# A change to a kernel

A Trainium2 kernel in raw Bass for eight cores. Each change is traced through the code before it is run; then its result is given, and at the end why.

## The reference

~~~python
import math
import jax, jax.numpy as jnp
from jax import lax
import numpy as np
D_MODEL = 1024
BATCH = 8
SEQ = 2048
DEPTH = 1
HEAD_DIM = 64
HEADS_PER_GROUP = 8
ATTN_GROUPS = ((128, 1), (512, 4), (2048, 16))
N_ATTN_GROUPS = len(ATTN_GROUPS)
ATTN_WIDTH = HEADS_PER_GROUP * HEAD_DIM
Q_BLOCK = 128
ROPE_THETA = 500000.0
ROPE_DIMS = HEAD_DIM // 4
GMLP_WIDTH = 512
GMLP_GROUPS = 8
GMLP_GROUP_DIM = GMLP_WIDTH // GMLP_GROUPS
CHUNK = 128
EPS = 1e-6
QKV_COLS = N_ATTN_GROUPS * 3 * ATTN_WIDTH
OFF_GATE_A = QKV_COLS
OFF_Z_B = OFF_GATE_A + ATTN_WIDTH
OFF_GATE_B = OFF_Z_B + 2 * GMLP_WIDTH
OFF_MERGE_A = OFF_GATE_B + GMLP_WIDTH
OFF_MERGE_B = OFF_MERGE_A + D_MODEL
IN_COLS = OFF_MERGE_B + D_MODEL
kernel_name = "hybrid_dilated_attn_gmlp_block"
def rms_norm(x, g):
    xf = x.astype(jnp.float32)
    y = xf * lax.rsqrt(jnp.mean(xf * xf, axis=-1, keepdims=True) + EPS)
    return (y * g.astype(jnp.float32)).astype(x.dtype)
def layer_norm(x, g, b):
    xf = x.astype(jnp.float32)
    mu = jnp.mean(xf, axis=-1, keepdims=True)
    var = jnp.mean(jnp.square(xf - mu), axis=-1, keepdims=True)
    y = (xf - mu) * lax.rsqrt(var + EPS) * g.astype(jnp.float32) + b.astype(jnp.float32)
    return y.astype(x.dtype)
def partial_rope(x, positions):
    half = ROPE_DIMS // 2
    freqs = ROPE_THETA ** (-jnp.arange(0, ROPE_DIMS, 2, dtype=jnp.float32) / ROPE_DIMS)
    ang = positions.astype(jnp.float32)[..., None] * freqs
    cos = jnp.cos(ang)[:, :, None, :]
    sin = jnp.sin(ang)[:, :, None, :]
    xf = x.astype(jnp.float32)
    x1 = xf[..., :half]
    x2 = xf[..., half:ROPE_DIMS]
    rot = jnp.concatenate([x1 * cos - x2 * sin, x2 * cos + x1 * sin, xf[..., ROPE_DIMS:]], axis=-1)
    return rot.astype(x.dtype)
def dilated_window_attention(q, k, v, window, dilation):
    B, S, H, E = q.shape
    n_back = window // dilation
    L = S // dilation
    n_blk = -(-L // Q_BLOCK)
    Lp = n_blk * Q_BLOCK
    kb_len = Q_BLOCK + n_back
    qr = q.astype(jnp.float32).reshape(B, L, dilation, H, E)
    kr = k.astype(jnp.float32).reshape(B, L, dilation, H, E)
    vr = v.astype(jnp.float32).reshape(B, L, dilation, H, E)
    qp = jnp.pad(qr, ((0, 0), (0, Lp - L), (0, 0), (0, 0), (0, 0)))
    qb = qp.reshape(B, n_blk, Q_BLOCK, dilation, H, E)
    pad_k = ((0, 0), (n_back, Lp - L), (0, 0), (0, 0), (0, 0))
    kp = jnp.pad(kr, pad_k)
    vp = jnp.pad(vr, pad_k)
    idx = (jnp.arange(n_blk) * Q_BLOCK)[:, None] + jnp.arange(kb_len)[None, :]
    kb = kp[:, idx]
    vb = vp[:, idx]
    s = jnp.einsum('bnqrhe,bnkrhe->brhnqk', qb, kb) * (1.0 / math.sqrt(E))
    qq = jnp.arange(Q_BLOCK)[:, None]
    kk = jnp.arange(kb_len)[None, :]
    blk = jnp.arange(n_blk)[:, None, None]
    diff = qq + n_back - kk
    key_m = blk * Q_BLOCK - n_back + kk
    valid = (diff >= 0) & (diff <= n_back) & (key_m >= 0)
    s = jnp.where(valid, s, -jnp.inf)
    m = jnp.max(s, axis=-1, keepdims=True)
    p = jnp.exp(s - m)
    den = jnp.sum(p, axis=-1)
    lse = m[..., 0] + jnp.log(den)
    o = jnp.einsum('brhnqk,bnkrhe->bnqrhe', p, vb)
    o = o / jnp.transpose(den, (0, 3, 4, 1, 2))[..., None]
    o = o.reshape(B, Lp, dilation, H, E)[:, :L].reshape(B, S, H, E)
    lse = jnp.transpose(lse, (0, 3, 4, 1, 2)).reshape(B, Lp, dilation, H)[:, :L].reshape(B, S, H)
    return o, lse
def setup_inputs(seed: int = 0) -> dict:
    key = jax.random.key(seed)
    ks = jax.random.split(key, 16)
    D = D_MODEL
    f32 = jnp.float32
    x = jax.random.normal(ks[0], (BATCH, SEQ, D), f32)
    c = jax.random.normal(ks[1], (BATCH, D), f32)
    offs = jax.random.randint(ks[2], (BATCH, 1), 0, 1024, dtype=jnp.int32)
    positions = offs + jnp.arange(SEQ, dtype=jnp.int32)[None, :]
    norm_g = 1.0 + 0.02 * jax.random.normal(ks[3], (D,), f32)
    w_ada = 0.2 * jax.random.normal(ks[4], (D, 3 * D), f32) * D ** -0.5
    b_ada = 0.02 * jax.random.normal(ks[5], (3 * D,), f32)
    w_in = jax.random.normal(ks[6], (D, IN_COLS), f32) * D ** -0.5
    q_norm_g = 1.0 + 0.02 * jax.random.normal(ks[7], (N_ATTN_GROUPS, HEAD_DIM), f32)
    k_norm_g = 1.0 + 0.02 * jax.random.normal(ks[8], (N_ATTN_GROUPS, HEAD_DIM), f32)
    sgu_ln_g = 1.0 + 0.02 * jax.random.normal(ks[9], (GMLP_WIDTH,), f32)
    sgu_ln_b = 0.02 * jax.random.normal(ks[10], (GMLP_WIDTH,), f32)
    w_spatial = 0.5 * jax.random.normal(ks[11], (GMLP_GROUPS, CHUNK, CHUNK), f32) * CHUNK ** -0.5
    b_spatial = 1.0 + 0.02 * jax.random.normal(ks[12], (GMLP_GROUPS, CHUNK), f32)
    w_branch_a = jax.random.normal(ks[13], (ATTN_WIDTH, D), f32) * ATTN_WIDTH ** -0.5
    w_branch_b = jax.random.normal(ks[14], (GMLP_WIDTH, D), f32) * GMLP_WIDTH ** -0.5
    w_out = jax.random.normal(ks[15], (D, D), f32) * D ** -0.5
    return {"x": x, "c": c, "positions": positions, "norm_g": norm_g,
            "w_ada": w_ada, "b_ada": b_ada, "w_in": w_in,
            "q_norm_g": q_norm_g, "k_norm_g": k_norm_g,
            "sgu_ln_g": sgu_ln_g, "sgu_ln_b": sgu_ln_b,
            "w_spatial": w_spatial, "b_spatial": b_spatial,
            "w_branch_a": w_branch_a, "w_branch_b": w_branch_b, "w_out": w_out}
def reference(x, c, positions, norm_g, w_ada, b_ada, w_in, q_norm_g, k_norm_g,
              sgu_ln_g, sgu_ln_b, w_spatial, b_spatial, w_branch_a, w_branch_b, w_out):
    B, S, D = x.shape
    causal_chunk = jnp.tril(jnp.ones((CHUNK, CHUNK), dtype=bool))
    for layer in range(DEPTH):
        ada = jax.nn.silu(c) @ w_ada + b_ada
        shift, scale, gate = jnp.split(ada, 3, axis=-1)
        h = rms_norm(x, norm_g) * (1.0 + scale[:, None, :]) + shift[:, None, :]
        z = h @ w_in
        qkv = z[..., :QKV_COLS].reshape(B, S, N_ATTN_GROUPS, 3, HEADS_PER_GROUP, HEAD_DIM)
        outs, lses = [], []
        for g, (window, dilation) in enumerate(ATTN_GROUPS):
            q = partial_rope(rms_norm(qkv[:, :, g, 0], q_norm_g[g]), positions)
            k = partial_rope(rms_norm(qkv[:, :, g, 1], k_norm_g[g]), positions)
            v = qkv[:, :, g, 2]
            o, lse = dilated_window_attention(q, k, v, window, dilation)
            outs.append(o)
            lses.append(lse)
        o_all = jnp.stack(outs, axis=0)
        w_grp = jax.nn.softmax(jnp.stack(lses, axis=0), axis=0)
        attn = jnp.sum(w_grp[..., None] * o_all, axis=0).reshape(B, S, ATTN_WIDTH).astype(x.dtype)
        y_a = attn * jax.nn.silu(z[..., OFF_GATE_A:OFF_Z_B])
        uv = jax.nn.gelu(z[..., OFF_Z_B:OFF_GATE_B], approximate=False)
        u, v = jnp.split(uv, 2, axis=-1)
        v = layer_norm(v, sgu_ln_g, sgu_ln_b)
        n_chunks = S // CHUNK
        vc = v.reshape(B, n_chunks, CHUNK, GMLP_GROUPS, GMLP_GROUP_DIM)
        w_s = jnp.where(causal_chunk[None], w_spatial, 0.0)
        sv = jnp.einsum('gts,bnsgc->bntgc', w_s, vc) + b_spatial.T[None, None, :, :, None]
        y_b = u * sv.reshape(B, S, GMLP_WIDTH)
        y_b = y_b * jax.nn.silu(z[..., OFF_GATE_B:OFF_MERGE_A])
        merged = (jax.nn.sigmoid(z[..., OFF_MERGE_A:OFF_MERGE_B]) * (y_a @ w_branch_a)
                  + jax.nn.sigmoid(z[..., OFF_MERGE_B:IN_COLS]) * (y_b @ w_branch_b))
        out = merged @ w_out
        x = x + gate[:, None, :] * out
    return x
~~~

## The kernel

This version passes the check below. Parts that the changes do not touch are left out, as marked.

~~~python
import math
from contextlib import ExitStack
import numpy as np
import concourse.bass as bass
import concourse.mybir as mybir
from concourse.bass_utils import run_bass_kernel_spmd
F32 = mybir.dt.float32
BF16 = mybir.dt.bfloat16
I32 = mybir.dt.int32
AF = mybir.ActivationFunctionType
ALU = mybir.AluOpType
D = 1024
S = 2048
NT = 16
KC = 8
# ... lines 16 to 25 left out
class Prog:
# ... lines 27 to 42 left out
        for st, n in dims[1:]:
# ... lines 44 to 59 left out
    def op(self, eng, fn, r=(), w=(), slot=None, after=()):
# ... lines 61 to 81 left out
        if eng == "pe":
            need.pop("pe", None)
# ... lines 84 to 89 left out
        if slot is None:
            sk, inc = eng, 1
        else:
            sk, inc = "dma_" + slot, 16
# ... lines 94 to 96 left out
        if slot is None:
            s[eng] = val
        self.snap[(sk, val)] = s
        if slot is None and eng == "pe":
            self.know[eng][eng] = val
        self.ops[eng].append((waits, fn, sk, inc))
# ... lines 103 to 120 left out
def build_nc():
    nc = bass.Bass("TRN2", target_bir_lowering=False, dynamic_dma_scratch_size=8192)
    dt = nc.dram_tensor
    x_d = dt("x", [S, D], F32, kind="ExternalInput").ap()
# ... lines 125 to 128 left out
    wv_d = dt("w_v", [4, 128, 4096], F32, kind="ExternalInput").ap()
# ... lines 130 to 136 left out
    cst_d = dt("cst", [128, 1152], F32, kind="ExternalInput").ap()
# ... lines 138 to 140 left out
    P = Prog()
    CAP = 215 * 1024
    arena = nc.alloc_sbuf_tensor("arena", [128, CAP // 2], BF16).ap()
    ps = nc.alloc_psum_tensor("ps", [128, 4096], F32).ap()
    def mem(kb, shape, dtype, byte=0):
        es = 2 if dtype == BF16 else 4
        o = kb * 1024 + byte
        n = 1
        for s_ in shape:
            n *= s_
        assert o + n * es <= CAP
        v = arena[:, o // 2:(o + n * es) // 2]
        if dtype != BF16:
            v = v.bitcast(dtype)
        if len(shape) == 2:
            v = v.rearrange("p (a b) -> p a b", a=shape[0])
        elif len(shape) == 3:
            v = v.rearrange("p (a b c) -> p a b c", a=shape[0], b=shape[1])
        return v
    def bank(i, n=1):
        return ps[:, i * 512:(i + n) * 512]
    hT = mem(0, [KC, S], BF16)
    cst = mem(32, [1152], BF16)
    ident = cst[:, 0:128]
    ones64 = cst[:, 128:192]
    sel = (cst[:, 192:224], cst[:, 1120:1152])
    masks = cst[:, 224:1120].rearrange("p (j q) -> p j q", j=7)
    mD = cst[:, 224:352]
# ... lines 169 to 183 left out
    ssq = sm[:, 32:48]
    rstd = sm[:, 48:64]
# ... lines 186 to 188 left out
    bnst = sm[:, 80:176].rearrange("p (j k) -> p j k", j=16)
    mv = sm[:, 176:208].rearrange("p (j k) -> p j k", j=16)
    nwt = sm[:, 208:272].rearrange("p (j k) -> p j k", j=4)
    Ctab = mem(40, [1024], BF16)
    Stab = mem(42, [1024], BF16)
    lnb_t = mem(44, [512], BF16)
    V = [mem(46 + 16 * g, [16, 512], BF16) for g in range(3)]
    Tb = [mem(o, [2, S], BF16) for o in (110, 206, 198, 94, 102)]
# ... lines 197 to 202 stand in the diff
    rsb = [mem(164 + 4 * i, [1024], F32) for i in range(3)]
    pT = [mem(o, [2, 512], BF16) for o in (176, 178, 180, 36)]
    fin_t = [mem(o, [512], F32) for o in (182, 146)]
    fin_z = [mem(o, [512], F32) for o in (184, 148)]
    NRING = 6
    ring = [mem(186 + 2 * i, [KC, 128], BF16) for i in range(NRING)]
    bank_i = [0]
# ... lines 210 to 214 left out
    def c_qk(hp, g, role):
        return (hp * 3 + g) * 2 + role
    seq = [(hp, g) for hp in range(4) for g in range(3)]
    order = [c_qk(0, g, role) for g in range(3) for role in range(2)] + [c_qk(1, 0, role) for role in range(2)]
    for hp in range(4):
        if hp + 1 < 4:
            order += [c_qk(hp + 1, g, role) for g in (1, 2) for role in range(2)]
            order.append(24 + hp)
            if hp + 2 < 4:
                order += [c_qk(hp + 2, 0, role) for role in range(2)]
# ... lines 225 to 229 left out
    def w_load_upto(n, after=()):
        while wnext[0] < min(n, len(order)):
            i = wnext[0]
            s_ = i % NRING
            src = order[i]
            P.op("pool", lambda e, s_=s_, src=src: e.dma_start(out=ring[s_], in_=wch_d[src].rearrange("p (k c) -> p k c", k=KC)),
                 w=[ring[s_]], slot="ring%d" % s_, after=after)
            wslot[src] = s_
            wnext[0] += 1
    def ring_w(c, ahead):
        w_load_upto(order.index(c) + 1 + ahead)
        return ring[wslot[c]]
    def dense(b, w, toks):
        def fn(e):
            ins = None
            for kc in range(KC):
                ins = e.matmul(bank(b), w[:, kc, :], hT[:, kc, toks], start=(kc == 0), stop=(kc == KC - 1))
            return ins
        P.op("pe", fn, r=[w] + [hT[:, kc, toks] for kc in range(KC)], w=[bank(b)])
    def dense_tok(b, w, toks):
        def fn(e):
            ins = None
            for kc in range(KC):
                ins = e.matmul(bank(b), hT[:, kc, toks], w[:, kc, :], start=(kc == 0), stop=(kc == KC - 1))
            return ins
        P.op("pe", fn, r=[w] + [hT[:, kc, toks] for kc in range(KC)], w=[bank(b)])
    cbc = mem(106, [D], F32)
    posi = mem(78, [1024], I32)
    ang = mem(82, [1024], F32)
    kf = mem(86, [1024], F32)
# ... lines 260 to 266 stand in the diff
    wv0 = mem(126, [KC, 512], BF16)
    wv1 = mem(134, [KC, 512], BF16)
    wv2 = mem(142, [KC, 512], BF16)
    gst = [mem(o, [D], F32) for o in (138, 142, 146)]
    crow = mem(102, [D], F32)[0:1, :]
    ones_r = mem(182, [128], F32)[0:1, :]
    P.op("act", lambda e: e.dma_start(out=crow, in_=c_d), w=[crow], slot="crow")
    P.op("act", lambda e: e.dma_start(out=smalls, in_=smalls_d), w=[smalls], slot="smalls")
    def ada_load(i):
        b = adabuf[i % 6]
        if i == 0 or i == 7:
            for u in range(2):
                P.op("sp", lambda e, u=u: e.dma_start(out=b[:, u, :], in_=wada_d[:, 2 * i + u, :]), w=[b[:, u, :]], slot="ada%d_%d" % (i, u))
# ... lines 280 to 287 stand in the diff
             w=[wv0[:, k2, :]], slot="wv0_%d" % h, after=after)
    ada_load(0)
    ada_load(1)
    x_load(0)
    x_load(1)
    ada_load(2)
    x_load(2)
    x_load(3)
# ... lines 296 to 298 left out
    P.op("pool", lambda e: e.dma_start(out=cst[:, 0:224], in_=cst_d[:, 0:224]), w=[cst[:, 0:224]], slot="cst", after=[adabuf[0]])
# ... lines 300 to 302 left out
    def c_rows(e):
        ins = None
        for h in range(2):
            ins = e.matmul(bank(4 + h), ones_r, crow[:, h * 512:(h + 1) * 512], start=True, stop=True)
        return ins
# ... lines 308 to 312 left out
    def pos_load():
        for h in range(2):
            P.op("sp", lambda e, h=h: e.dma_start(out=posi[64 * h:64 * h + 64, :], in_=pos_d[h:h + 1, :].partition_broadcast(64)),
                 w=[posi[64 * h:64 * h + 64, :]], slot="pos%d" % h)
    tab_ops = [
        lambda: P.op("dve", lambda e: e.tensor_copy(out=ang, in_=posi), r=[posi], w=[ang]),
        lambda: P.op("dve", lambda e: e.tensor_scalar(out=kf, in0=ang, scalar1=frq_lo, scalar2=None, op0=ALU.mult), r=[ang, smalls], w=[kf]),
        lambda: P.op("dve", lambda e: e.scalar_tensor_tensor(out=ang, in0=ang, scalar=frq_hi, in1=kf, op0=ALU.mult, op1=ALU.add),
                     r=[ang, kf, smalls], w=[ang])]
    for yy, offs in ((yS, 0.5), (yC, 0.75)):
        tab_ops += [
            lambda yy=yy, offs=offs: P.op("dve", lambda e: e.tensor_scalar(out=yy, in0=ang, scalar1=INV_HI, scalar2=offs, op0=ALU.mult, op1=ALU.add),
                                          r=[ang], w=[yy]),
            lambda yy=yy: P.op("dve", lambda e: e.scalar_tensor_tensor(out=yy, in0=ang, scalar=INV_LO, in1=yy, op0=ALU.mult, op1=ALU.add),
# ... lines 327 to 332 left out
    def sin_ops():
        P.op("act", lambda e: e.activation(out=Stab, in_=yS, func=AF.Sin, scale=sin_sc, bias=sin_bi), r=[yS, smalls], w=[Stab])
        P.op("act", lambda e: e.activation(out=Ctab, in_=yC, func=AF.Sin, scale=cos_sc, bias=cos_bi), r=[yC, smalls], w=[Ctab])
    def ada_piece(i):
        b = adabuf[i % 6]
        for u in range(2):
            j = 2 * i + u
            P.op("dve", lambda e, u=u, j=j: e.scalar_tensor_tensor(out=b[:, u, :], in0=b[:, u, :], scalar=1.0, in1=cbc, op0=ALU.mult,
                                                                   op1=ALU.mult, accum_out=ada[:, j:j + 1]),
                 r=[b[:, u, :], cbc], w=[b[:, u, :], ada[:, j:j + 1]])
        j = 2 * i
        P.op("dve", lambda e, j=j: e.tensor_tensor(out=ada[:, j:j + 2], in0=ada[:, j:j + 2], in1=adab[:, j:j + 2], op=ALU.add),
             r=[ada[:, j:j + 2], smalls], w=[ada[:, j:j + 2]])
        P.op("dve", lambda e, j=j, i=i: e.scalar_tensor_tensor(out=Acol[:, i:i + 1], in0=ada[:, j + 1:j + 2], scalar=1.0,
                                                               in1=normg[:, i:i + 1], op0=ALU.add, op1=ALU.mult),
# ... lines 348 to 366 stand in the diff
                ins = None
                for u in range(2):
                    for k2 in range(2):
                        kc = 2 * b + k2
                        o = b * 512 + k2 * 256 + u * 128
                        ins = e.matmul(ps[:, o:o + 128], xn[(2 * pr + u) % 4][:, kc * 128:(kc + 1) * 128], ident, start=True, stop=True)
                return ins
            P.op("pe", fn, r=[xn[(2 * pr) % 4], xn[(2 * pr + 1) % 4], ident], w=[bank(b)])
    def x_evac(pr):
        tk = slice(pr * 256, pr * 256 + 256)
        for b in range(4):
            on_act = (b == 3) or (b == 1 and pr % 2 == 1)
            for k2 in range(2):
                kc = 2 * b + k2
                src = ps[:, b * 512 + k2 * 256:b * 512 + k2 * 256 + 256]
                sh = ada[:, 2 * kc:2 * kc + 1]
                sc = Acol[:, kc:kc + 1]
                dst = hT[:, kc, tk]
                if on_act:
                    P.op("act", lambda e, dst=dst, src=src, sh=sh, sc=sc: e.activation(out=dst, in_=src, func=AF.Identity, bias=sh, scale=sc),
                         r=[src, sh, sc], w=[dst])
                else:
                    P.op("dve", lambda e, dst=dst, src=src, sh=sh, sc=sc: e.tensor_scalar(out=dst, in0=src, scalar1=sc, scalar2=sh,
                                                                                         op0=ALU.mult, op1=ALU.add),
                         r=[src, sh, sc], w=[dst])
# ... lines 392 to 396 left out
    def x_mod(kc):
        v = hT[:, kc, 0:512]
        P.op("dve", lambda e: e.tensor_scalar(out=v, in0=v, scalar1=Acol[:, kc:kc + 1], scalar2=ada[:, 2 * kc:2 * kc + 1], op0=ALU.mult, op1=ALU.add),
             r=[v, Acol[:, kc:kc + 1], ada[:, 2 * kc:2 * kc + 1]], w=[v])
    later = []
    def emit(blk):
        n = len(later)
        blk()
        todo = later[:n]
        del later[:n]
        for f in todo:
            f()
    def run_later():
        while later:
            later.pop(0)()
    def tok_slice(g, blk):
        d = DIL[g]
        nb = 16 // d
        r, n = blk // nb, blk % nb
        st = 128 * n * d + r
        return slice(st, st + 127 * d + 1, d)
    wv_t = (wv0, wv1, wv2)
    v_i = [0]
    def v_block(g, blk):
        b = nextbank()
        dense_tok(b, wv_t[g], tok_slice(g, blk))
        v_i[0] += 1
        if v_i[0] % 2:
            P.op("act", lambda e: e.copy(out=V[g][:, blk, :], in_=bank(b)), r=[bank(b)], w=[V[g][:, blk, :]])
        else:
            P.op("dve", lambda e: e.tensor_copy(out=V[g][:, blk, :], in_=bank(b)), r=[bank(b)], w=[V[g][:, blk, :]])
    def proj_block(k, tb, role):
        hp, g = seq[k]
        T = Tb[k % 5]
        b = nextbank()
        ts_ = slice(tb * 512, tb * 512 + 512)
# ... lines 433 to 439 stand in the diff
            later.append(lambda: later.append(nsteps[k]["stats"]))
    def proj_blocks(k):
        return [lambda tb=tb, role=role: proj_block(k, tb, role) for tb in range(4) for role in range(2)]
    prog = {"stats": 0, "gather": 0, "rope": 0, "final": 0, "load": 0}
    rs_loads = []
    def loads():
        while prog["load"] < 4 * prog["stats"] and prog["load"] - prog["final"] < 3:
            rs_loads[prog["load"] // 4](prog["load"] % 4)
            prog["load"] += 1
    def norm_steps(k):
        hp, g = seq[k]
        T = Tb[k % 5]
# ... lines 452 to 455 left out
        def gather(h):
            for role in range(2):
                p0 = 64 * h + 32 * role
                src = T[48:80, role, h * 1024:(h + 1) * 1024]
                P.op("sp", lambda e, p0=p0, src=src: e.dma_start(out=Rt[p0:p0 + 32, :], in_=src),
                     r=[src], w=[Rt[p0:p0 + 32, :]], slot="rg%d_%d" % (k % 2, 2 * h + role))
        def stats():
            b = nextbank()
            def fn(e):
# ... lines 465 to 474 stand in the diff
            P.op("pool", lambda e: e.dma_start(out=scr, in_=rows), r=[stat], w=[skey], slot="scr%d" % (k % 2))
        pieces = [(0, 0), (1, 0), (0, 1), (1, 1)]
        def rs_load(i):
            role, h = pieces[i]
            buf = rsb[(4 * k + i) % 3]
            for e_ in range(2):
                dst = buf[64 * e_:64 * e_ + 64, :].rearrange("p (t n) -> p t n", t=2)
                src = scr_v[role, h, e_].partition_broadcast(64)
                P.op("pool", lambda e, dst=dst, src=src: e.dma_start(out=dst, in_=src), r=[skey], w=[dst], slot="rsb%d_%d" % ((4 * k + i) % 3, e_))
        def rope_a():
            P.op("dve", lambda e: e.tensor_scalar(out=Rt, in0=Rt, scalar1=gR[:, g:g + 1], scalar2=None, op0=ALU.mult),
# ... lines 486 to 488 left out
        def rope_b():
            P.op("dve", lambda e: e.tensor_tensor(out=Rt, in0=Rt, in1=Ctab, op=ALU.mult), r=[Rt, Ctab], w=[Rt])
            P.op("dve", lambda e: e.tensor_tensor(out=Rp, in0=Rp, in1=Stab, op=ALU.mult), r=[Rp, Stab], w=[Rp])
            P.op("dve", lambda e: e.tensor_tensor(out=Rt, in0=Rt, in1=Rp, op=ALU.add), r=[Rt, Rp], w=[Rt])
            for h in range(2):
                for role in range(2):
                    p0 = 64 * h + 32 * role
                    dst = T[48:80, role, h * 1024:(h + 1) * 1024]
                    P.op("sp", lambda e, p0=p0, dst=dst: e.dma_start(out=dst, in_=Rt[p0:p0 + 32, :]),
                         r=[Rt[p0:p0 + 32, :]], w=[dst], slot="rw%d" % (2 * h + role))
        def final(i):
            role, h = pieces[i]
            buf = rsb[(4 * k + i) % 3]
            t_ = T[:, role, h * 1024:(h + 1) * 1024]
            gc = gfin[:, 2 * g + role:2 * g + role + 1]
            P.op("dve", lambda e: e.scalar_tensor_tensor(out=t_, in0=t_, scalar=gc, in1=buf, op0=ALU.mult, op1=ALU.mult),
                 r=[t_, buf, smalls], w=[t_])
        def s1():
            assert prog["stats"] == k
            stats()
            rs_loads.append(rs_load)
# ... lines 510 to 523 stand in the diff
            final(i)
            prog["final"] += 1
            loads()
        return dict(gather=gather_half, stats=s1, rope=rope, final=[lambda i=i: fin_(i) for i in range(4)])
    nsteps = [norm_steps(k) for k in range(12)]
    unit_ctr = [0]
    fin_done = set()
    fin2 = []
    def att_units(hp, strided):
        qgroups = []
        if not strided:
            for i in range(4):
                subs = []
                for n in range(4):
                    blk = 4 * i + n
                    cols = slice(128 * n, 128 * n + 128)
                    if blk > 0:
                        subs.append((0, blk - 1, blk, cols, 1))
                    subs.append((0, blk, blk, cols, 0))
# ... lines 543 to 555 left out
        for qi, subs in qgroups:
            units = [subs[i:i + 4] for i in range(0, len(subs), 4)]
            for ui, un in enumerate(units):
                pt = pT[unit_ctr[0] % 4]
                unit_ctr[0] += 1
                first, last = ui == 0, ui == len(units) - 1
# ... lines 562 to 565 left out
                def S_stage(un=un, pt=pt, nj=nj, Ts=Ts):
                    def fn(e):
                        ins = None
                        for j, (g, kb, qb, _c, _t) in enumerate(un):
                            T = Ts[j]
                            for e_ in range(2):
                                rows = slice(64 * e_, 64 * e_ + 64)
                                ins = e.matmul(sS[:, e_, j, :], T[rows, 1, tok_slice(g, kb)], T[rows, 0, tok_slice(g, qb)], start=True, stop=True)
                        return ins
# ... lines 575 to 577 left out
                    P.op("pe", fn, r=rd, w=[bank(0, 2)])
                    n = nj * 128
                    P.op("act", lambda e: e.activation(out=pt[:, :, 0:n], in_=ps[:, 0:1024].rearrange("p (e n) -> p e n", e=2)[:, :, 0:n],
                                                       func=AF.Exp, scale=0.125), r=[bank(0, 2)], w=[pt])
                def M_stage(pt=pt, nj=nj, types=types):
# ... lines 583 to 586 left out
                    P.op("dve", lambda e: e.tensor_tensor(out=pv, in0=pv, in1=mk, op=ALU.mult), r=[pt, masks], w=[pt])
                def PV_stage(un=un, pt=pt, first=first, last=last):
                    pv = pt.rearrange("p e (j q) -> p e j q", j=4)
                    def fn(e):
                        ins = None
                        for j, (g, kb, qb, cols, _t) in enumerate(un):
                            st = first and j == 0
                            sp_ = last and j == len(un) - 1
                            for e_ in range(2):
                                orow = slice(64 * e_, 64 * e_ + 64)
                                hcol = slice((hp * 2 + e_) * 64, (hp * 2 + e_) * 64 + 64)
                                e.matmul(bank(2)[orow, cols], V[g][:, kb, hcol], pv[:, e_, j, :], start=st, stop=sp_)
                            for e_ in range(2):
                                orow = slice(64 * e_, 64 * e_ + 64)
                                ins = e.matmul(bank(3)[orow, cols], ones64, pv[:, e_, j, :], start=st, stop=sp_)
                        return ins
                    P.op("pe", fn, r=[pt, ones64] + [V[u_[0]][:, u_[1], :] for u_ in un], w=[bank(2, 2)])
                def post(qi=qi):
                    src = ps[:, 1024:2048].rearrange("p (a n) -> p a n", a=2)
                    if not strided:
                        t0 = qi * 512
                        assert hp == 0 or (hp - 1, qi) in fin_done
# ... lines 609 to 613 left out
                out.append((S_stage, M_stage, PV_stage, post if last else None, ui, strided, qi))
        return out
    def fin_block(hp, tb, ft, fz, hold=None):
        ts_ = slice(tb * 512, tb * 512 + 512)
# ... lines 618 to 621 left out
        P.op("act", lambda e: e.activation(out=ft, in_=bank(b), func=AF.Exp, scale=-1.0), r=[bank(b)], w=[ft])
        P.op("act", lambda e: e.copy(out=fz, in_=bank(b)), r=[bank(b)], w=[fz])
        def f1():
            P.op("dve", lambda e: e.scalar_tensor_tensor(out=ft, in0=ft, scalar=1.0, in1=ad, op0=ALU.add, op1=ALU.mult),
                 r=[ft, ad], w=[ft])
            P.op("act", lambda e: e.activation(out=ft, in_=ft, func=AF.Ln), r=[ft], w=[ft])
            P.op("act", lambda e: e.activation(out=ft, in_=ft, func=AF.Exp, scale=-1.0), r=[ft], w=[ft])
            fin2.append((tb, f2)) if hold is None else hold.append(f2)
        def f2():
            fin_done.add((hp, tb))
            P.op("dve", lambda e: e.tensor_tensor(out=ft, in0=an, in1=ft, op=ALU.mult), r=[an, ft], w=[ft])
            P.op("dve", lambda e: e.tensor_tensor(out=yaT[:, hp, ts_], in0=ft, in1=fz, op=ALU.mult),
                 r=[ft, fz], w=[yaT[:, hp, ts_]])
        (later if hold is None else hold).append(f1)
    w_load_upto(2, after=[adabuf[3]])
    ada_piece(0)
# ... lines 638 to 644 stand in the diff
        x_load(t)
    for pr in range(2):
        x_stats(pr, "act")
        x_trans(pr)
# ... lines 649 to 657 stand in the diff
        ada_piece(i)
        x_mod(i)
        if i == 6:
            def warm(e):
                ins = None
                for _ in range(32):
# ... lines 664 to 704 stand in the diff
    cbg = mem(134, [D], F32)
    def gate_c():
        P.op("sp", lambda e: e.dma_start(out=cbg, in_=cbc), r=[cbc], w=[cbg], slot="cbg")
    def gate_piece(j):
        b = gst[j % 3]
        P.op("dve", lambda e: e.scalar_tensor_tensor(out=b, in0=b, scalar=1.0, in1=cbg, op0=ALU.mult, op1=ALU.mult,
                                                     accum_out=ada[:, 16 + j:17 + j]), r=[b, cbg], w=[b, ada[:, 16 + j:17 + j]])
    def gate_end():
        P.op("dve", lambda e: e.tensor_tensor(out=gcol, in0=ada[:, 16:24], in1=adab[:, 16:24], op=ALU.add), r=[ada[:, 16:24], smalls], w=[gcol])
        P.op("dve", lambda e: e.tensor_scalar(out=gcol, in0=gcol, scalar1=0.5, scalar2=None, op0=ALU.mult), r=[gcol], w=[gcol])
    def gate_store():
# ... lines 716 to 721 left out
        P.op("sp", lambda e: e.dma_start(out=g_scr.rearrange("(k p) o -> k (p o)", p=128), in_=grow), r=[grow], w=["g_scr"], slot="gscr")
    wvb = mem(94, [KC, 512], BF16)
# ... lines 724 to 731 left out
    def V1b(i):
        return lambda: v_block(1, (i % 4) * 4 + i // 4)
    def V2b(i):
        return lambda: v_block(2, i)
    def Pb(k):
        return [(lambda tb=tb, role=role: proj_block(k, tb, role), (k, tb) if role else None) for tb in range(4) for role in range(2)]
    def spread(units, blocks, weight):
        n = len(units)
        tot = float(sum(weight[i % len(weight)] for i in range(n)))
        cum, bi = 0.0, 0
        for i in range(n):
            cum += weight[i % len(weight)]
            hi = min(len(blocks), int(round(cum / tot * len(blocks))))
            slots.append((units[i], blocks[bi:hi]))
            bi = hi
# ... lines 747 to 755 stand in the diff
    all_units = []
    def wvb_load():
        P.op("pool", lambda e: e.dma_start(out=wvb, in_=wv_d[3].rearrange("p (k c) -> p k c", k=KC)), w=[wvb], slot="wvb")
    wug = [mem(46 + 2 * i, [KC, 128], BF16) for i in range(8)]
    def wug_load():
        for c in range(4):
            for (i, src) in ((c, 28 + c), (4 + c, 32 + c)):
                P.op("pool", lambda e, i=i, src=src: e.dma_start(out=wug[i], in_=wch_d[src].rearrange("p (k c) -> p k c", k=KC)),
                     w=[wug[i]], slot="wug%d" % i)
# ... lines 765 to 767 left out
    def sv_load():
        P.op("pool", lambda e: e.dma_start(out=WsT, in_=wsp_d), w=[WsT], slot="wsp")
        P.op("sp", lambda e: e.dma_start(out=bsp_t, in_=bsp_d), w=[bsp_t], slot="bsp")
    def sv_mask():
        P.op("dve", lambda e: e.tensor_tensor(out=WsT, in0=WsT, in1=mD.unsqueeze(1).broadcast_to([128, 8, 128]), op=ALU.mult), r=[WsT, mD], w=[WsT])
        P.op("dve", lambda e: e.tensor_scalar(out=lngh, in0=lngc, scalar1=0.5, scalar2=None, op0=ALU.mult), r=[smalls], w=[lngh])
    def sv_const():
        b = nextbank()
        pv = bank(b).rearrange("p (c q) -> p c q", c=4)
        def fn(e):
            ins = None
            for gg in range(8):
                r0 = 64 * (gg % 2)
                ins = e.matmul(pv[r0:r0 + 64, gg // 2, :], lnb_t[:, gg * 64:gg * 64 + 64], WsT[:, gg, :], start=True, stop=True)
            return ins
        P.op("pe", fn, r=[lnb_t, WsT], w=[bank(b)])
        P.op("dve", lambda e: e.tensor_tensor(out=svc, in0=pv, in1=bsp_t, op=ALU.add), r=[bank(b), bsp_t], w=[svc])
        P.op("dve", lambda e: e.tensor_scalar(out=svc, in0=svc, scalar1=0.5, scalar2=None, op0=ALU.mult), r=[svc], w=[svc])
    def wv2_load():
        P.op("pool", lambda e: e.dma_start(out=wv2, in_=wv_d[2].rearrange("p (k c) -> p k c", k=KC)), w=[wv2], slot="wv2")
# ... lines 788 to 791 left out
    for hp in range(4):
# ... lines 793 to 797 left out
        if hp == 0:
            blocks = []
            p3 = Pb(3)
            for i in range(8):
                blocks += [p3[i], plain(V1b(8 + i))]
            blocks += [plain(V2b(i)) for i in range(16)]
        else:
            gb = [plain(lambda tb=tb, hp=hp: fin_block(hp - 1, tb, fin_t[tb % 2], fin_z[tb % 2])) for tb in range(1, 4)]
            if hp + 1 < 4:
                pn = Pb(3 * hp + 3) + Pb(3 * hp + 4)[0:2 * hp + 2]
            else:
                pn = [plain(lambda t=t: vraw_block(t)) for t in range(6)]
# ... lines 810 to 815 left out
            assert not pn
# ... lines 817 to 821 left out
        if hp + 1 < 4:
            blocks = Pb(3 * hp + 4)[(0, 4, 6)[hp]:] + Pb(3 * hp + 5)
        else:
            blocks = []
            for i in range(4):
                blocks.append(plain(lambda i=i: fin_block(3, i, g3_t[i], g3_z[i], g3_hold)))
                if i < 2:
                    blocks.append(plain(lambda i=i: vraw_block(6 + i)))
        spread(ub, blocks, {1: [2, 1, 1, 1, 1, 1, 1, 1, 1, 1, 1, 0], 2: [2, 1, 1, 1, 1, 1, 1, 1, 1, 0, 0, 0]}.get(hp, [1, 1, 2]))
        if hp < 3:
            slots[-1][1].append(plain(lambda hp=hp: fin_block(hp, 0, fin_t[0], fin_z[0])))
        all_units += ua + ub
    t_start, t = [], 0.0
    done_at = {}
    for i, (u, bl) in enumerate(slots):
        t_start.append(t)
        t += (T_UNIT if u is not None else 0.0) + T_BLOCK * len(bl)
        for f, tag in bl:
            if tag is not None:
                done_at[tag] = i
    t_start.append(t)
    at = {}
    last = {"stats": 0, "rope": 0, "final": 0}
    def put(i, f):
        at.setdefault(min(i, len(slots) - 1), []).append(f)
    def slot_of(t_):
        i = 0
        while i + 1 < len(slots) and t_start[i + 1] <= t_:
            i += 1
        return i
    flat = [(i, tag) for i, (u, bl) in enumerate(slots) for f, tag in bl]
    stat_at = {}
    for n_, (i, tag) in enumerate(flat):
        if tag is not None and tag[1] == 3:
            stat_at[tag[0]] = flat[min(n_ + 2, len(flat) - 1)][0]
# ... lines 857 to 867 stand in the diff
        t_f = max(min(t_f, t_start[dead] - 4.0), t_start[last["rope"]] + 7.0)
        t_d = min(t_start[dead], t_f + 12.0)
        put(last["rope"], n["rope"])
        for i in range(4):
# ... lines 872 to 883 stand in the diff
    put(b0 - 2, gate_c)
    for j in range(3):
        put(b0, lambda j=j: gate_load(j))
    for j in range(8):
        def gp(j=j):
            gate_piece(j)
            if 2 < j + 2 < 8 and j:
# ... lines 891 to 893 left out
        put(b0 + 3 + j, gp)
    put(starts[(3, 1)] + 1, sv_load)
    put(starts[(3, 1)] + 4, sv_mask)
    put(wvb_at[0], wvb_load)
    put(starts[(3, 1)] + 5, wug_load)
# ... lines 899 to 914 left out
    for i, (u, bl) in enumerate(slots):
        if u is None:
            for f in at.get(i, ()):
                f()
            for f, tag in bl:
                emit(f)
# ... lines 921 to 927 left out
        if u[3] is not None and not strided:
            while fin2 and fin2[0][0] <= u[6]:
                fin2.pop(0)[1]()
# ... lines 931 to 939 left out
        for j, (f, tag) in enumerate(bl):
            emit(f)
# ... lines 942 to 958 left out
    bank_set[0] = list(range(8))
    wba = mem(70, [4, D], BF16)
    wbb = mem(78, [4, D], BF16)
    wout = mem(198, [KC, D], BF16)
# ... lines 963 to 967 left out
    P.op("pool", lambda e: e.dma_start(out=wba, in_=wba_d.rearrange("p (k c) -> p k c", k=4)), w=[wba], slot="wba")
    P.op("pool", lambda e: e.dma_start(out=wbb, in_=wbb_d.rearrange("p (k c) -> p k c", k=4)), w=[wbb], slot="wbb")
# ... lines 970 to 987 left out
    def v_root(t0, n):
# ... lines 989 to 993 left out
        todo.append(lambda: P.op("dve", lambda e: e.tensor_scalar(out=y_.bitcast(I32), in0=y_.bitcast(I32), scalar1=-1.0, scalar2=1597463007.0, op0=ALU.mult, op1=ALU.add),
             r=[y_], w=[y_]))
        for _ in range(3):
            todo.append(lambda: P.op("dve", lambda e: e.tensor_tensor(out=a_, in0=y_, in1=y_, op=ALU.mult), r=[y_], w=[a_]))
            todo.append(lambda: P.op("dve", lambda e: e.tensor_tensor(out=a_, in0=a_, in1=v_, op=ALU.mult), r=[a_, v_], w=[a_]))
            todo.append(lambda: P.op("dve", lambda e: e.tensor_scalar(out=a_, in0=a_, scalar1=-0.5, scalar2=1.5, op0=ALU.mult, op1=ALU.add), r=[a_], w=[a_]))
# ... lines 1000 to 1006 left out
    def sv_block(tb, c, i):
        b = nextbank()
        pv = bank(b).rearrange("p (j q) -> p j q", j=4)
        def fn(e):
            ins = None
            for j in range(4):
                for u in range(2):
                    gg = 2 * c + u
                    ins = e.matmul(pv[64 * u:64 * u + 64, j, :], vn[(4 * tb + j) % 8][:, gg * 64:gg * 64 + 64], WsT[:, gg, :], start=True, stop=True)
# ... lines 1016 to 1075 left out
    for fc in range(KC):
        wa = ring_w(36 + 2 * fc, 4)
        wb = ring_w(37 + 2 * fc, 4)
        for tb in range(4):
# ... lines 1080 to 1082 left out
            ba, bb, pa, pb = nextbank(), nextbank(), nextbank(), nextbank()
            dense(ba, wa, ts_)
            dense(bb, wb, ts_)
            def branch(bk, wt, src, fc=fc, ts_=ts_):
                def fn(e):
                    ins = None
                    for kc in range(4):
                        ins = e.matmul(bank(bk), wt[:, kc, fc * 128:(fc + 1) * 128], src[:, kc, ts_], start=(kc == 0), stop=(kc == 3))
# ... lines 1091 to 1110 left out
    for t in range(NT):
        o = ot[t % 4]
        xi = xo[t % 4]
        for hf in range(2):
            b = nextbank()
            hs = slice(hf * 512, hf * 512 + 512)
            def fn(e, b=b, hs=hs, t=t):
                ins = None
                for fc in range(KC):
                    ins = e.matmul(bank(b), mg[fc][:, t * 128:(t + 1) * 128], wout[:, fc, hs], start=(fc == 0), stop=(fc == KC - 1))
# ... lines 1121 to 1134 left out
    with ExitStack() as es:
# ... lines 1136 to 1139 left out
        def replay(engname, e):
            for (waits, fn, sk, inc) in P.ops[engname]:
# ... lines 1142 to 1151 left out
                ins = fn(e)
                if own is not None:
                    ins.wait_op(sems[own[0]], own[1], "sem-ge")
                ins.then_inc(sems[sk], inc)
        @block.tensor
        def _(e):
            replay("pe", e)
        @block.scalar
        def _(e):
            replay("act", e)
        @block.vector
        def _(e):
            replay("dve", e)
        @block.gpsimd
        def _(e):
            replay("pool", e)
        @block.sync
        def _(e):
# ... lines 1170 to 1176 left out
    for role, o in enumerate((192, 1120)):
# ... lines 1178 to 1222 left out
        for role in range(2):
# ... lines 1224 to 1267 left out
~~~

## The check

Each version is built for the chip and then run in the instruction-level simulator with its race detector on. The run must end, and the outputs must be finite and agree with the reference within bounds. A version can fail by a data race, a semaphore race, a deadlock, NaN or inf, wrong values, a read of memory that it has not written, or a refusal by the build. The simulator fills memory that was never written with NaN and refuses most reads of bytes that still belong to an earlier tile.

## Change 1, to the kernel above

~~~diff
--- before.py
+++ after.py
@@ -197,6 +197,9 @@
     acc = mem(118, [2, S], F32)
     yaT = mem(134, [4, S], BF16)
     sqb = [[mem(150 + 2 * i, [512], BF16), mem(151 + 2 * i, [512], BF16)] for i in range(4)] + [[mem(45, [512], BF16), mem(214, [512], BF16)]]
+    sq1 = [[mem(142 + 2 * i + j, [512], BF16) for j in range(2)] for i in range(4)]
+    def sq(k, tb):
+        return sq1[tb] if k == 1 else sqb[(4 * k + tb) % 5]
     Rts = [mem(o, [1024], BF16) for o in (158, 38)]
     Rp = mem(160, [1024], BF16)
     stat = mem(162, [512], F32)
@@ -260,7 +263,7 @@
     yS = mem(90, [1024], F32)
     yC = mem(118, [1024], F32)
     adabuf = [mem(46 + 8 * i, [2, D], F32) for i in range(6)]
-    xb_off = (94, 98, 118, 122, 206, 210, 198, 202)
+    xb_off = (94, 98, 118, 122) + tuple(range(62, 94, 4)) + (94, 98, 118, 122)
     xbuf = [mem(o, [D], F32) for o in xb_off]
     xn = [mem(164 + 2 * i, [D], BF16) for i in range(4)]
     junk = mem(172, [D], BF16)
@@ -280,8 +283,8 @@
         else:
             P.op("sp", lambda e: e.dma_start(out=b, in_=wada_d[:, 2 * i:2 * i + 2, :]), w=[b], slot="ada%d" % (i % 6))
     def x_load(t, after=()):
-        b = xbuf[t % 8]
-        P.op("sp", lambda e: e.dma_start(out=b, in_=x_d[t * 128:(t + 1) * 128, :]), w=[b], slot="x%d" % (t % 8), after=after)
+        b = xbuf[t]
+        P.op("sp", lambda e: e.dma_start(out=b, in_=x_d[t * 128:(t + 1) * 128, :]), w=[b], slot="x%d" % t, after=after)
     def wv0_load(h, after):
         k2 = slice(4 * h, 4 * h + 4)
         P.op("pool", lambda e: e.dma_start(out=wv0[:, k2, :], in_=wv_d[0].rearrange("p (k c) -> p k c", k=KC)[:, k2, :]),
@@ -348,19 +351,19 @@
              r=[ada[:, j + 1:j + 2], smalls], w=[Acol[:, i:i + 1]])
     def x_stats(pr, eng):
         for t in (2 * pr, 2 * pr + 1):
-            P.op("act", lambda e, t=t: e.activation(out=junk, in_=xbuf[t % 8], func=AF.Square, accum_out=ssq[:, t:t + 1]),
-                 r=[xbuf[t % 8]], w=[junk, ssq[:, t:t + 1]])
+            P.op("act", lambda e, t=t: e.activation(out=junk, in_=xbuf[t], func=AF.Square, accum_out=ssq[:, t:t + 1]),
+                 r=[xbuf[t]], w=[junk, ssq[:, t:t + 1]])
         c2 = slice(2 * pr, 2 * pr + 2)
         P.op("act", lambda e: e.activation(out=rstd[:, c2], in_=ssq[:, c2], func=AF.Ln, bias=epsc, scale=1.0 / D),
              r=[ssq[:, c2], epsc], w=[rstd[:, c2]])
         P.op("act", lambda e: e.activation(out=rstd[:, c2], in_=rstd[:, c2], func=AF.Exp, scale=-0.5), r=[rstd[:, c2]], w=[rstd[:, c2]])
         for t in (2 * pr, 2 * pr + 1):
             if eng == "act":
-                P.op("act", lambda e, t=t: e.activation(out=xn[t % 4], in_=xbuf[t % 8], func=AF.Copy, scale=rstd[:, t:t + 1]),
-                     r=[xbuf[t % 8], rstd[:, t:t + 1]], w=[xn[t % 4]])
+                P.op("act", lambda e, t=t: e.activation(out=xn[t % 4], in_=xbuf[t], func=AF.Copy, scale=rstd[:, t:t + 1]),
+                     r=[xbuf[t], rstd[:, t:t + 1]], w=[xn[t % 4]])
             else:
-                P.op("dve", lambda e, t=t: e.tensor_scalar(out=xn[t % 4], in0=xbuf[t % 8], scalar1=rstd[:, t:t + 1], scalar2=None, op0=ALU.mult),
-                     r=[xbuf[t % 8], rstd[:, t:t + 1]], w=[xn[t % 4]])
+                P.op("dve", lambda e, t=t: e.tensor_scalar(out=xn[t % 4], in0=xbuf[t], scalar1=rstd[:, t:t + 1], scalar2=None, op0=ALU.mult),
+                     r=[xbuf[t], rstd[:, t:t + 1]], w=[xn[t % 4]])
     def x_trans(pr):
         for b in range(4):
             def fn(e, b=b):
@@ -433,7 +436,7 @@
         ahead = 1 if k in (7, 10) and tb < 2 else 4
         dense(b, ring_w(c_qk(hp, g, role), ahead - 1 if role else ahead), ts_)
         P.op("act", lambda e: e.copy(out=T[:, role, ts_], in_=bank(b)), r=[bank(b)], w=[T[:, role, ts_]])
-        P.op("act", lambda e: e.activation(out=sqb[(4 * k + tb) % 5][role], in_=bank(b), func=AF.Square), r=[bank(b)], w=[sqb[(4 * k + tb) % 5][role]])
+        P.op("act", lambda e: e.activation(out=sq(k, tb)[role], in_=bank(b), func=AF.Square), r=[bank(b)], w=[sq(k, tb)[role]])
         if role == 1 and tb % 2:
             nsteps[k]["gather"](tb // 2)
         if role == 1 and tb == 3:
@@ -465,10 +468,10 @@
                 ins = None
                 for role in range(2):
                     for tb in range(4):
-                        ins = e.matmul(bank(b)[32 * tb:32 * tb + 32, :], sel[role], sqb[(4 * k + tb) % 5][role], start=(role == 0), stop=(role == 1),
+                        ins = e.matmul(bank(b)[32 * tb:32 * tb + 32, :], sel[role], sq(k, tb)[role], start=(role == 0), stop=(role == 1),
                                        tile_position=(0, 32 * tb))
                 return ins
-            P.op("pe", fn, r=list(sel) + [sqb[(4 * k + tb) % 5][role] for tb in range(4) for role in range(2)], w=[bank(b)])
+            P.op("pe", fn, r=list(sel) + [sq(k, tb)[role] for tb in range(4) for role in range(2)], w=[bank(b)])
             P.op("act", lambda e: e.activation(out=stat, in_=bank(b), func=AF.Ln, bias=epsc, scale=1.0), r=[bank(b), epsc], w=[stat])
             P.op("act", lambda e: e.activation(out=stat, in_=stat, func=AF.Exp, scale=-0.5), r=[stat], w=[stat])
             rows = stat[0:128:8, :]
@@ -510,14 +513,15 @@
             prog["stats"] = k + 1
             loads()
         def rope():
-            assert prog["gather"] == k + 1
+            assert prog["gather"] > k and prog["rope"] == k
             prog["rope"] = k + 1
             rope_a()
             rope_b()
         def gather_half(h):
-            assert prog["rope"] >= k - 1 and prog["gather"] == k
+            assert prog["rope"] >= k - 1
             gather(h)
             if h:
+                assert prog["gather"] == k
                 prog["gather"] = k + 1
         def fin_(i):
             assert prog["rope"] > k and prog["final"] == 4 * k + i and prog["load"] > 4 * k + i
@@ -638,7 +642,8 @@
     ada_load(6)
     ada_piece(1)
     ada_load(7)
-    wv0_load(0, [adabuf[1][:, 0, :]])
+    w_load_upto(4, after=[adabuf[1][:, 0, :]])
+    wv0_load(0, [adabuf[1][:, 1, :]])
     wv0_load(1, [adabuf[1][:, 1, :]])
     x_load(4, after=[wv0[:, 0, :]])
     for t in range(5, 8):
@@ -649,9 +654,8 @@
         x_raw(pr)
     for i in range(2, 5):
         ada_piece(i)
-    for t in range(8, 12):
+    for t in range(8, 16):
         x_load(t)
-    pos_load()
     for i in range(5):
         x_mod(i)
     for i in range(5, 8):
@@ -664,41 +668,32 @@
                     ins = e.matmul(ps[:, 3584:3712], ident, ident, start=True, stop=True)
                 return ins
             P.op("pe", warm, r=[ident, hT[:, 6, 0:128]], w=[bank(7)])
-    P.op("pool", lambda e: e.dma_start(out=cst[:, 224:1152], in_=cst_d[:, 224:1152]), w=[cst[:, 224:1152]], slot="cst2", after=[xbuf[3]])
-    P.op("pool", lambda e: e.dma_start(out=wv1, in_=wv_d[1].rearrange("p (k c) -> p k c", k=KC)), w=[wv1], slot="wv1", after=[xbuf[3]])
+    P.op("pool", lambda e: e.dma_start(out=cst[:, 224:1152], in_=cst_d[:, 224:1152]), w=[cst[:, 224:1152]], slot="cst2", after=[xbuf[11]])
+    P.op("pool", lambda e: e.dma_start(out=wv1, in_=wv_d[1].rearrange("p (k c) -> p k c", k=KC)), w=[wv1], slot="wv1", after=[xbuf[11]])
     P.op("pool", lambda e: e.dma_start(out=lnb_t, in_=lnb_d.partition_broadcast(128)), w=[lnb_t], slot="lnb")
-    P0 = proj_blocks(0)
+    P0, P1 = proj_blocks(0), proj_blocks(1)
     for q in range(4):
         v0 = 4 * q
         vb = [lambda j=j: v_block(0, v0 + j) for j in range(4)]
-        pb = [P0.pop(0), P0.pop(0)]
+        pb = P0[2 * q:2 * q + 2] + P1[2 * q:2 * q + 2]
         blocks = vb[0:2] + pb + vb[2:4] if q else pb + vb
         more = q < 3
+        tr = {6: 2, 7: 3} if q == 0 else {3: 2 * q + 2, 6: 2 * q + 3}
+        xs = {3: 2, 4: 3, 7: 4} if q == 0 else {2: 2 * q + 3, 5: 2 * q + 4}
         for j, blk in enumerate(blocks):
-            if more and j == (5, 2, 1)[q]:
-                x_trans(2 * q + 2)
+            if more and j in tr:
+                x_trans(tr[j])
+            emit(blk)
+            if more and j in tr:
+                x_evac(tr[j])
+            if more and j in xs and xs[j] < 8:
+                x_stats(xs[j], "dve")
             if q == 1 and j == 0:
-                x_trans(3)
-            if more and q and j == 4:
-                x_trans(2 * q + 3)
-            emit(blk)
-            if q == 0 and j == 1:
-                x_stats(2, "dve")
-                x_stats(3, "dve")
-                for t in range(12, 16):
-                    x_load(t)
-            if more and j == (5, 2, 1)[q]:
-                x_evac(2 * q + 2)
-            if q == 1 and j == 0:
-                x_evac(3)
-            if more and q and j == 4:
-                x_evac(2 * q + 3)
-            if q == 0 and j == 5:
-                x_stats(4, "dve")
-            if q == 1 and j in (1, 2, 4):
-                x_stats({1: 5, 2: 6, 4: 7}[j], "dve")
-            if q > 1 and j % 2 and tab_ops:
+                pos_load()
+            if q > 1 and tab_ops:
                 tab_ops.pop(0)()
+    assert not tab_ops
+    sin_ops()
     def gate_load(j):
         b = gst[j % 3]
         P.op("act", lambda e: e.dma_start(out=b, in_=wada_d[:, 16 + j, :]), w=[b], slot="gst%d" % (j % 3))
@@ -747,9 +742,9 @@
     def plain(f):
         return (f, None)
     pre = []
-    pb = Pb(1) + Pb(2)
+    pb = Pb(2)
     for i in range(8):
-        pre += [pb[2 * i], pb[2 * i + 1], plain(V1b(i))]
+        pre += [pb[i], plain(V1b(i))]
     for blk in pre:
         slots.append((None, [blk]))
     starts = {}
@@ -857,11 +852,11 @@
     for k in range(12):
         hp, g = seq[k]
         n = nsteps[k]
-        st = stat_at[k] + 1 if k else 2
-        end = t_start[done_at[(k, 3)] + 1] if k else 0.0
+        st = stat_at[k] + 1 if k > 1 else 0
+        end = t_start[done_at[(k, 3)] + 1] if k > 1 else 0.0
         dead = starts[(hp, g)] - (4 if g == 0 else 3)
-        t_rope = end + 5.0 if k else t_start[9]
-        last["rope"] = max(slot_of(t_rope), last["rope"], done_at[(k, 3)] + 1 if k else 0)
+        t_rope = end + 5.0 if k > 1 else t_start[1 + 4 * k]
+        last["rope"] = max(slot_of(t_rope), last["rope"], done_at[(k, 3)] + 1 if k > 1 else 0)
         if t_start[last["rope"]] < t_rope - 1.0:
             last["rope"] += 1
         t_f = max(t_start[last["rope"]] + 12.0, t_start[st] + 11.0)
@@ -872,12 +867,6 @@
             last["final"] = max(last["final"], min(slot_of(t_f + max(t_d - t_f, 0.0) * i / 3.0), dead), last["rope"], st)
             put(last["final"], n["final"][i])
         assert last["final"] <= dead, (k, last, dead)
-    for i in range(6):
-        for _ in range(2):
-            if tab_ops:
-                put(i, tab_ops.pop(0))
-    put(6, sin_ops)
-    assert not tab_ops
     put(len(pre) - 6, wv2_load)
     a0 = starts[(0, 0)]
     b0 = starts[(0, 1)]
~~~

### Trace

1. Hunks in diff order.
   - `sq1`/`sq(k, tb)`: eight 1 KiB buffers at KiB 142 to 150, used for k == 1; other k keep `sqb`.
   - `xb_off`: 16 entries. t 0..3 at 94, 98, 118, 122; t 4..11 at 62, 66, ..., 90; t 12..15 at 94, 98, 118, 122 again.
   - `x_load`, `x_stats`: index `xbuf[t]`, slots `x0`..`x15`.
   - `proj_block`, `stats`: use `sq`.
   - `rope`, `gather_half`: loosened order assertions.
   - Prologue: `w_load_upto(4, ...)` added, and the first `wv0_load` waits on another part of `adabuf[1]`.
   - `x_load` of 8..15 in one loop; `pos_load` moved.
   - `cst2` and `wv1` wait on `xbuf[11]`.
   - Main prologue loop: `P0` and `P1` interleaved, with new `tr`/`xs` tables; `sin_ops()` follows the loop.
   - `pre`: only `Pb(2)`. Scheduling for k = 0, 1 changed; the later `tab_ops` placement removed.

2. `sq1` at 142 to 150 shares bytes with `wv2` (142), `gst` (142, 146), `yaT` and `fin_t`/`fin_z` (146, 148). Is `wv2` loaded before stats(1) reads `sq1`?
   - In q = 3 the blocks are v, v, P0[6], P0[7], P1[6], P1[7], v, v. P0[7] at j = 3 appends its lambda to `later`; j = 4 turns it into stats(0); j = 5 runs stats(0).
   - P1[7] at j = 5 appends; j = 6 turns it into stats(1); j = 7 runs it.
   - `put(len(pre) - 6, wv2_load)` is slot 10 of the later slots, so the read is recorded first. `P.op` gets both regions. Closed.

3. New `xbuf` places. `adabuf = [mem(46 + 8 * i, [2, D], F32) ...]`: `adabuf[2]` is 62 to 70, `adabuf[3]` 70 to 78, `adabuf[4]` 78 to 86, `adabuf[5]` 86 to 94. So `xbuf[4]` and `xbuf[5]` are the two halves of `adabuf[2]`, `xbuf[6]` and `xbuf[7]` of `adabuf[3]`, and `xbuf[10]` and `xbuf[11]` of `adabuf[5]`. Is every ada piece consumed before the x load lands on it?
   - Record order: `ada_piece(0)`, `ada_load(6)`, `ada_piece(1)`, `ada_load(7)`, the weight loads, `x_load(4, after=[wv0[:, 0, :]])`, x_load(5..7).
   - Only then comes `for pr in range(2)`, and after it `for i in range(2, 5): ada_piece(i)`.
   - `ada_piece(2)` reads `adabuf[2 % 6]`, bytes 62 to 70. The last recorded write there is x_load(4) and x_load(5). Its operands are therefore rows of x, not `w_ada`.
   - A read-after-write dependency on these regions makes the multiply wait for exactly that wrong data. The `after` of x_load(4) names `wv0`, not `ada_piece(2)`, and a DMA cannot be ordered after an op recorded later.
   - `ada_piece(3)` likewise reads x tiles 6 and 7. `ada_piece(4)` is recorded before x_load(8), so it is sound.
   - x_load(10) and x_load(11) are recorded in `for t in range(8, 16)`, before `for i in range(5, 8)`, so `ada_piece(5)` reads x.
   - In the old code t 4..7 sat at 206, 210, 198, 202, clear of 46 to 94, and t 8..11 reused 94, 98, 118, 122.
   - Consequence: the shift and scale columns for kc 2, 3 and 5 become dot products of x rows with `cbc`. `ada_piece` also writes its product back over `b`, so `xbuf[4..7]` and `xbuf[10..11]` hold x times `cbc` when x_stats(2), (3) and (5) read them. Both effects are finite and large.

4. x_load(12..15) at 94, 98, 118, 122: x_stats(0) and (1) read t 0..3 in `for pr in range(2)`, before `for t in range(8, 16)`. Closed. Do later writers arrive too early? `yC` at 118 is written by `tab_ops` at q > 1. x_stats(6) reads t = 12, 13, and at q = 1 `xs = {2: 5, 5: 6}`; x_stats(7) falls at q = 2, j = 2 and reads 118 and 122 (t = 14, 15). Six tab ops can come by j = 5 and the first two popped before j = 2 touch `ang` and `kf`. The first `yS` write (90 to 94) comes later still. Closed.

5. `posi` at 78 is loaded at q = 1, j = 0, over `xbuf[8]`. x_stats(4) for t = 8, 9 runs at q = 0, j = 7, so its reads precede. `ang` at 82 is `xbuf[9]`, also done. Closed.

6. The x tables: q = 0 transposes pairs 2 at j = 6 and 3 at j = 7; stats for 2 and 3 ran at j = 3 and 4. q = 1 transposes 4 and 5 at j = 3 and 6; stats 5 at j = 2. q = 2 transposes 6 and 7, with 6 from q = 1, j = 5 and 7 from q = 2, j = 2. `xn[t % 4]` holds two pairs: stats 4 is recorded after x_trans(2). Closed.

7. The weight ring with P0 and P1 interleaved. `NRING = 6`, and `order[0..5]` are the hp 0 chunks, `order[6]` is `c_qk(1, 0, 0)`.
   - q = 0 runs P0[0], P0[1], P1[0], P1[1].
   - P0[0]: `ahead = 4`, index 0, `w_load_upto(5)`. P0[1]: index 1, ahead 3, again 5.
   - P1[0]: index 2, ahead 4, `w_load_upto(7)`. That records i = 5 into slot 5 and i = 6 into slot 6 % 6 = 0, overwriting `ring[0]`.
   - q = 1, P0[2]: `ring_w(c_qk(0,0,0), 4)` loads nothing and returns `ring[wslot[0]]`, still slot 0, which now holds `c_qk(1, 0, 0)`.
   - So group 0 queries of head pair 0 for tokens 512 to 2047 (tb 1, 2, 3) are projected with head pair 1's query weights. Previously P1 began after P0 was finished, so slot 0 was free. P1's later blocks also stop at 7, so slot 1 survives here.
   - Again a correctly ordered read of wrong, initialised data.

8. Assertions of the reordered steps. gather(1, h = 0) in q = 1 sees rope 0 >= 0. gather(0, h = 1) at q = 3 sets 1, then gather(1, h = 1) finds gather == 1. rope(0) is put at slot 1 and rope(1) at slot 5; the k = 2 half gather is at slot 6 and needs rope >= 1. `Rts` alternates by k. No refusal found there.

9. `tab_ops` count: q = 2 and q = 3 pop at most 16 times over 8 blocks each. The list begins with three entries and two rounds of at least two; the remaining entries are left out, so the assertion cannot be summed exactly. The old code drained at most 6 pops in the loop plus 12 later, so a list above 16 is conceivable but not shown.

10. Weighing. Steps 3 and 7 are certain on every schedule, since the record order itself binds the wrong contents. All the bytes were written, so a never-written read does not follow, and the arena is one allocation, so no tile ownership is broken. Could the large scales overflow? Scale values near 19 in 384 channels push gate pre-activations to tens; `Exp` with scale -1 in `fin_block` comes near float32's limit only in the extreme tail, so inf is possible but less likely than plain disagreement. The forecast is finite wrong values, first met through `ada_piece(2)` reading x rows.

Verdict before the run: it gives wrong values (chance of passing: 3 in 100).

### Result

The version produced NaN or inf.

~~~text
NonfiniteError: arena has 1 nonfinite elements, 0.00152587890625%
~~~

## Trying a fix

Steps 3 and 7 found both faults. One nonfinite element is 0.00152587890625% of 65536, a 128 by 512 operand such as `ft`; the likely source is `fin_block`, with the large `Exp` values that step 10 weighed. A repair can record x loads after their ada pieces and hold chunk 6 back.

~~~diff
--- before.py
+++ after.py
@@ -434,5 +434,5 @@
         b = nextbank()
         ts_ = slice(tb * 512, tb * 512 + 512)
-        ahead = 1 if k in (7, 10) and tb < 2 else 4
+        ahead = 1 if k in (7, 10) and tb < 2 else 3 if k == 1 and tb < 3 else 4
         dense(b, ring_w(c_qk(hp, g, role), ahead - 1 if role else ahead), ts_)
         P.op("act", lambda e: e.copy(out=T[:, role, ts_], in_=bank(b)), r=[bank(b)], w=[T[:, role, ts_]])
@@ -646,7 +646,4 @@
     wv0_load(0, [adabuf[1][:, 1, :]])
     wv0_load(1, [adabuf[1][:, 1, :]])
-    x_load(4, after=[wv0[:, 0, :]])
-    for t in range(5, 8):
-        x_load(t)
     for pr in range(2):
         x_stats(pr, "act")
@@ -655,5 +652,6 @@
     for i in range(2, 5):
         ada_piece(i)
-    for t in range(8, 16):
+    x_load(4, after=[wv0[:, 0, :]])
+    for t in range(5, 10):
         x_load(t)
     for i in range(5):
@@ -661,4 +659,7 @@
     for i in range(5, 8):
         ada_piece(i)
+        if i == 5:
+            for t in range(10, 16):
+                x_load(t)
         x_mod(i)
         if i == 6:
~~~

Pieces 2 to 4 are now recorded before `x_load(4)` to `x_load(9)`, and piece 5 before `x_load(10)`, so each product reads `w_ada`. For k = 1, tb < 3, both roles stop the ring at six chunks; chunk 6 enters slot 0 only after `P0` has finished. The later loads wait for VectorE work that needs only x rows 0 to 3, so no cycle is seen. A third, hidden fault in the earlier norm steps or left-out lines remains the main risk. Chance of passing: 84 in 100.

The patched version passed the check.

The pass bears out the patch, though it was not run on a chip. The `x_load` hunks cure the `adabuf` fault; no run tested the `ahead` hunk alone. Early issue of loads 4 to 7 is given up, and loads 12 to 15, which share no bytes with `adabuf[5]`, queue behind load 10. "needs only x rows 0 to 3" is false: tiles 0 to 3 are rows 0 to 511, and the pieces also need `w_ada` and `cbc`.

## Why change 1 failed

The deciding rule, as the `r` and `w` lists given to `P.op` imply, is that an op reads the last recorded write of its bytes. Tiles 4 to 7 used to lie clear of `adabuf`, and `P1` used to start after `P0` was recorded, which kept ring slot 0 free. A chip would be harmed too: the wrong scales follow from program order. That the inf arose in `fin_block` stays likely, not shown: in `f1`, where the value of its first `Exp` plus 1 is multiplied by `ad`, which left-out lines define.

The trace in hindsight. Step 3 found the defect; step 10 went wrong. It said `Exp` comes near float32's limit "only in the extreme tail" and called inf less likely, without counting. Taking `cbc` as silu(c), each sum over 1024 terms has spread near 19, and a gate pre-activation a spread of about sqrt(384 × 730 / 1024), near 16.5. `Exp` with scale -1 overflows below about -88.7, some 5.4 spreads out. With 2048 × 512 gate values on each of eight cores, an overflow is quite plausible, more so where a token's norm is above average. One inf stops the run before any comparison of outputs.

Step 7's second fault stands by the printed lines: P1[0] reaches `w_load_upto(7)`, which refills slot 0 before P0[2]. The patched version mends it together with the first, so the runs shown do not tell whether it alone would have failed the check. Its error is confined to the queries of two heads of one group, and the bounds might absorb it.

Step 9's open question is settled by the failing version itself, which was built and ran: `assert not tab_ops` held, and the patched version has the same loop.

To carry over. When a buffer is moved onto another's bytes, or blocks that refill a ring are interleaved with blocks that still read it, check that every read of the old contents is recorded before the new load. When wrong data stays finite, compute its spread and set it against the overflow limit of each `Exp` it feeds before choosing between wrong values and inf.
